# A change to a kernel

A Trainium2 kernel in raw Bass for eight cores. Each change is traced through the code before it is run; then its result is given, and at the end why.

## The inputs

From the reference program:

~~~python
D_MODEL = 1024
BATCH = 16
SEQ = 2048
DEPTH = 1
DEC_BATCH = 8
DEC_SEQ = 2048
PAST_LEN = 128
N_HEADS = 8
HEAD_DIM = 64
V_HEAD_DIM = 2 * HEAD_DIM
QK_WIDTH = 2 * N_HEADS * HEAD_DIM
V_WIDTH = N_HEADS * V_HEAD_DIM
N_FOURIER_GROUPS = 4
FOURIER_GROUP = 128
FOURIER_WIDTH = N_FOURIER_GROUPS * FOURIER_GROUP
IN_WIDTH = 2 * QK_WIDTH + V_WIDTH + FOURIER_WIDTH
N_BRANCHES = 2
D_FF = 4 * D_MODEL
ROPE_THETA = 10000.0
Q_BLOCK = 128
EPS = 1e-6
LAMBDA_STD = 0.1
kernel_name = "gated_diffattn_fnet_encoder"
def setup_inputs(seed: int = 0) -> dict:
    key = jax.random.key(seed)
    ks = jax.random.split(key, 20)
    f32 = jnp.float32
    def nrm(k, shape, scale):
        return jax.random.normal(k, shape, f32) * scale
    def gain(k, shape):
        return 1.0 + 0.02 * jax.random.normal(k, shape, f32)
    L = DEPTH
    return {
        "x_prompt": jax.random.normal(ks[0], (BATCH, SEQ, D_MODEL), f32),
        "x_sample": jax.random.normal(ks[1], (DEC_BATCH, DEC_SEQ, D_MODEL), f32),
        "g_mix": gain(ks[2], (L, D_MODEL)),
        "w_in": nrm(ks[3], (L, D_MODEL, IN_WIDTH), D_MODEL ** -0.5),
        "g_q": gain(ks[4], (L, HEAD_DIM)),
        "g_k": gain(ks[5], (L, HEAD_DIM)),
        "lam_q1": nrm(ks[6], (L, HEAD_DIM), LAMBDA_STD),
        "lam_k1": nrm(ks[7], (L, HEAD_DIM), LAMBDA_STD),
        "lam_q2": nrm(ks[8], (L, HEAD_DIM), LAMBDA_STD),
        "lam_k2": nrm(ks[9], (L, HEAD_DIM), LAMBDA_STD),
        "g_sub": gain(ks[10], (L, V_HEAD_DIM)),
        "w_attn_br": nrm(ks[11], (L, V_WIDTH, D_MODEL), V_WIDTH ** -0.5),
        "w_four_br": nrm(ks[12], (L, FOURIER_WIDTH, D_MODEL), FOURIER_WIDTH ** -0.5),
        "w_gate": nrm(ks[13], (L, D_MODEL, N_BRANCHES * D_MODEL), D_MODEL ** -0.5),
        "b_gate": nrm(ks[14], (L, N_BRANCHES * D_MODEL), 0.02),
        "w_out": nrm(ks[15], (L, D_MODEL, D_MODEL), D_MODEL ** -0.5),
        "g_mlp": gain(ks[16], (L, D_MODEL)),
        "w_up": nrm(ks[17], (L, D_MODEL, D_FF), D_MODEL ** -0.5),
        "w_down": nrm(ks[18], (L, D_FF, D_MODEL), D_FF ** -0.5),
    }
~~~

## The kernel

This version passes the check below. Parts that the changes do not touch are left out, as marked.

~~~python
import math
from contextlib import ExitStack
import numpy as np
import ml_dtypes
import concourse.bass as bass
import concourse.mybir as mybir
from concourse.bass_utils import run_bass_kernel_spmd
F32 = mybir.dt.float32
BF16 = mybir.dt.bfloat16
AF = mybir.ActivationFunctionType
ALU = mybir.AluOpType
AX = mybir.AxisListType
N_CORES = 8
SEQ = 2048
DM = 1024
NSEQ_CORE = 3
NT = SEQ // 128
NTC = SEQ // 512
EPS = 1e-6
LAMBDA_INIT = 0.8 - 0.6 * math.exp(-0.3 * 0)
ENGS = ("pe", "act", "dve", "pool", "sp")
EMBED_WAIT = True
SEM_LAT = 0.12
DMA_LAT = 1.8
DMA_BW = 0.36e6
TABLE_US = 1.3
def hpush(h, x):
    h.append(x)
    i = len(h) - 1
    while i > 0:
        p = (i - 1) // 2
        if h[p] <= x:
            break
        h[i] = h[p]
        i = p
    h[i] = x
# ... lines 37 to 54 left out
class Instr:
    __slots__ = ("eng", "fn", "deps", "is_dma", "sem", "target", "signal", "dur", "stream", "idx", "nbytes", "table", "succ", "npred", "ready", "end", "tag", "t0", "t1", "acc", "st", "why", "desc")
    def __init__(self, eng, fn, is_dma=False):
        self.eng = eng
        self.fn = fn
# ... lines 60 to 64 left out
        self.dur = 0.1
        self.stream = 0
        self.idx = 0
        self.nbytes = 0
        self.table = 0
# ... lines 70 to 78 left out
class Prog:
    def __init__(self, nc, stack):
        self.nc = nc
        self.stack = stack
# ... lines 83 to 89 left out
        for e in ("pe", "act", "dve", "pool"):
            self.eng_sem[e] = stack.enter_context(nc.semaphore("ms_" + e))
        self.dma_sems = {}
        self.slot_last = {}
    def _track(self, ins, reads, writes):
        deps = ins.deps
        for r in reads:
# ... lines 97 to 117 left out
        self.all.append(ins)
    def op(self, eng, fn, reads=(), writes=(), dur=0.1, table=0):
        ins = Instr(eng, fn)
        ins.dur = dur
        ins.table = table
        self._track(ins, reads, writes)
        return ins
    def dma(self, eng, fn, slot, reads=(), writes=(), nbytes=0, dur=0.5, after=()):
        ins = Instr(eng, fn, is_dma=True)
        ins.dur = dur
        ins.nbytes = nbytes
        if slot not in self.dma_sems:
            sem = self.stack.enter_context(self.nc.semaphore("dq%d" % len(self.dma_sems)))
            self.dma_sems[slot] = [sem, 0]
        ent = self.dma_sems[slot]
        ent[1] += 16
        ins.sem, ins.target = ent[0], ent[1]
        last = self.slot_last.get(slot)
        if last is not None:
            ins.deps.append((last, 1))
        self.slot_last[slot] = ins
        for a in after:
            ins.deps.append((a, 0))
        self._track(ins, reads, writes)
        return ins
    @staticmethod
    def _needed(ins, dep, kind):
        if dep.is_dma:
            return True
        if dep.eng == ins.eng and not ins.is_dma:
            return ins.eng != "pe"
        return True
# ... lines 150 to 160 left out
        table = [0]
        dma_free = [0.0]
        def prio(ins):
            if ins.eng == "pe":
                return (0 if ins.stream == 1 else 1, ins.idx)
            if ins.eng == "sp":
                return (0 if ins.nbytes < 0 else 1, ins.idx if ins.stream == 0 else ins.idx)
            return (0 if ins.stream == 0 else 1, ins.idx)
# ... lines 169 to 265 left out
                        elif ins.signal:
                            r.then_inc(ins.sem, 1)
                getattr(block, handles[e])(body)
CELL = 256
WN = 66560
NSLOT = 6
def wvc(lo, n):
    return [("w", c) for c in range(lo // CELL, (lo + n + CELL - 1) // CELL)]
def build_program(nseq, debug=False):
    nc = bass.Bass("TRN2", target_bir_lowering=False)
    def din(name, shape, dt):
        return nc.dram_tensor(name, list(shape), dt, kind="ExternalInput").ap()
    def dscr(name, shape, dt):
        return nc.dram_tensor(name, list(shape), dt, kind="Internal").ap()
# ... lines 280 to 287 left out
    vecs_d = din("vecs", [128, 20], F32)
    gbc_d = din("gbc", [2, 128, 1024], F32)
    gqk_d = din("gqk", [128, 4, 64], F32)
    lams_d = din("lams", [128, 4, 64], F32)
    cmat_d = din("cmat", [128, 3, 128], BF16)
    rope_d = din("rope", [128, 2, 16, 64], F32)
    dft_d = din("dft", [2, 2, 128, 8, 512], BF16)
    zodd_d = din("zodd", [128, 520], BF16)
    y_d = nc.dram_tensor("y", [nseq * SEQ, DM], F32, kind="ExternalOutput").ap()
    wb_gate = dscr("wb_gate", [4, 128, 4096], BF16)
    wb_attn = dscr("wb_attn", [2, 128, 4096], BF16)
    wb_four = dscr("wb_four", [1, 128, 4096], BF16)
    wb_out = dscr("wb_out", [2, 128, 4096], BF16)
    wb_up = dscr("wb_up", [8, 128, 4096], BF16)
    wb_down = dscr("wb_down", [8, 128, 4096], BF16)
    rt_d = dscr("rt", [16, 128, 256], F32)
    h_d = dscr("h", [nseq, 128, 8, SEQ], BF16)
    q_d = dscr("q", [nseq, 8, 128, SEQ], BF16)
    k_d = dscr("k", [nseq, 8, 128, SEQ], BF16)
    v_d = dscr("v", [nseq, 8, 128, SEQ], BF16)
    fr_d = dscr("fr", [nseq, 128, 4, SEQ], BF16)
    o_d = dscr("o", [nseq, 8, 128, SEQ], BF16)
    with ExitStack() as st:
        P = Prog(nc, st)
        def sb(name, shape, dt):
            return st.enter_context(nc.sbuf_tensor("sb_" + name, list(shape), dt))
        pall = st.enter_context(nc.psum_tensor("pall", [128, 8, 512], F32))
        cmat = sb("cmat", [128, 3, 128], BF16)
        zodd = sb("zodd", [128, 520], BF16)
        vecs = sb("vecs", [128, 20], F32)
        sm = sb("sm", [128, 96], F32)
        kb = [sb("kb%d" % i, [128, SEQ], BF16) for i in range(2)]
        vb = [sb("vb%d" % i, [128, SEQ], BF16) for i in range(2)]
        qz = [[sb("qz%d%d" % (i, m), [128, 1024], BF16) for m in range(2)] for i in range(2)]
        p0 = [sb("p0%d" % i, [128, SEQ], BF16) for i in range(3)]
        p1 = [sb("p1%d" % i, [128, SEQ], BF16) for i in range(2)]
        aT = [sb("aT%d" % i, [128, 2, SEQ], BF16) for i in range(3)]
        osb = sb("osb", [128, 512], F32)
        osq = sb("osq", [128, 512], BF16)
        ors = sb("ors", [128, 512], F32)
        oout = [sb("oout%d" % i, [128, 512], BF16) for i in range(2)]
        wr = sb("wr", [128, WN], BF16)
        onesm, ccm, nscm = [cmat[:, i, :] for i in range(3)]
        bg, gsub = vecs[:, 0:16], vecs[:, 16:17]
        epsc = sm[:, 0:1]
        neglam = sm[:, 1:2]
        gsub8 = sm[:, 2:3]
        def wvb(lo, n):
            return wr[:, lo:lo + n]
        def wvf(lo, n):
            return wr[:, lo:lo + n].bitcast(F32)
        def bank(i):
            return pall[:, i, :]
        def bres(i):
            return ("bank", i)
        def MM(out, lhsT, rhs, start, stop, reads, writes, n=512):
            P.op("pe", lambda e: e.matmul(out, lhsT=lhsT, rhs=rhs, start=start, stop=stop), reads, writes, dur=max(0.08, (n / 2.4 + 4) / 960.0))
        def ACT(out, in_, func, reads, writes, n, bias=None, scale=None, accum_out=None):
            kw = {}
            if bias is not None:
                kw["bias"] = bias
            if scale is not None:
                kw["scale"] = scale
            if accum_out is not None:
                kw["accum_out"] = accum_out
            tb = 2 if func == AF.Sigmoid else (1 if func in (AF.Exp, AF.Ln) else 0)
            r_ = P.op("act", lambda e: e.activation(out=out, in_=in_, func=func, **kw), reads, writes,
                      dur=(n + 205) / 1200.0 + (0.1 if accum_out is not None else 0.0), table=tb)
            r_.acc = accum_out is not None
            return r_
        def TT(out, in0, in1, op, reads, writes, n, fast=1, eng="dve"):
            return P.op(eng, lambda e: e.tensor_tensor(out=out, in0=in0, in1=in1, op=op), reads, writes, dur=(n / fast + 150) / 960.0)
        def STT(out, in0, scalar, in1, op0, op1, reads, writes, n):
            return P.op("dve", lambda e: e.scalar_tensor_tensor(out=out, in0=in0, scalar=scalar, in1=in1, op0=op0, op1=op1), reads, writes,
                        dur=(n + 200) / 960.0)
        def CP(out, in_, reads, writes, n, eng="dve"):
            if eng == "act":
                return ACT(out, in_, AF.Copy, reads, writes, n)
            return P.op(eng, lambda e: e.tensor_copy(out=out, in_=in_), reads, writes, dur=(n + 150) / 960.0)
        def DMA(q, out, in_, slot, reads, writes, nbytes, after=()):
            return P.dma(q, lambda e: e.dma_start(out=out, in_=in_), slot, reads=reads, writes=writes, nbytes=nbytes,
                         dur=0.55 if q == "sp" else 1.1, after=after)
        def DTR(out, in_, slot, reads, writes, tiles):
            return P.dma("sp", lambda e: e.dma_start_transpose(out=out, in_=in_), slot, reads=reads, writes=writes,
                         nbytes=-tiles * 5100, dur=0.1 + tiles * 0.019)
        DMA("sp", cmat[:], cmat_d, "c0", [], [("cmat",)], 98304)
        DMA("sp", vecs[:], vecs_d, "c1", [], [("vecs",)], 10240)
        DMA("sp", zodd[:], zodd_d, "c4", [], [("zodd",)], 133120)
        P.op("dve", lambda e: e.memset(epsc, EPS), [], [("sm", "eps")])
        for i in range(2):
            P.op("dve", lambda e, i=i: e.memset(qz[i][0][64:128, :], 0.0), [], [("qz", i, 0)], dur=1.2)
            P.op("dve", lambda e, i=i: e.memset(qz[i][1][0:64, :], 0.0), [], [("qz", i, 1)], dur=1.2)
        SL = 4096
        A_HT = 5 * SL
        HTN = 2064
        A_GB = A_HT + -(-8 * HTN // CELL) * CELL
        A_XA = (A_GB + 2048, A_GB + 4096)
        A_HB = (A_GB + 6144, A_GB + 7168)
        A_RT = (A_GB + 8192, A_GB + 8704)
        A_SQ = A_GB + 9216
        A_ZN = (A_SQ + 1024, A_SQ + 2048)
        A_T1 = A_SQ + 3072
        A_T2 = A_SQ + 4096
        A_QK = (A_SQ + 5120, A_SQ + 5632)
        A_ST = A_SQ + 6144
        A_VS = (A_ST + 8192, A_ST + 10240)
        assert A_VS[1] + 2048 <= WN
        F_E = A_GB
        F_O = F_E + 4096
        F_BS = (F_O + 4096, F_O + 5120)
        F_YC = F_O + 6144
        F_YS = F_YC + 2048
        F_WS = (F_YS + 2048, F_YS + 3072)
        F_FR = F_YS + 4096
        assert F_FR + 8192 <= WN
        D_O = NSLOT * SL
        D_H = D_O + 4096
        D_F = D_H + 4096
        D_MIX = D_F + 2048
        D_UT = D_MIX + 4096
        D_X1 = D_UT + 16384
        D_RL = (D_X1 + 8192, D_X1 + 8704)
        D_H2 = D_O
        D_GB = D_UT + 16384 - 2048
        D_HB = (D_UT + 16384 - 4096, D_UT + 16384 - 3072)
        assert D_RL[1] + 512 <= WN
        lt0 = A_ST
        lam_sb = wvf(lt0, 512).rearrange("p (a b) -> p a b", a=4)
        DMA("sp", lam_sb, lams_d, "c2", [], wvc(lt0, 512), 131072)
        gqk_sb = wvf(lt0 + 512, 512).rearrange("p (a b) -> p a b", a=4)
        DMA("sp", gqk_sb, gqk_d, "c3", [], wvc(lt0 + 512, 512), 131072)
        rp0 = lt0 + 1024
        DMA("sp", wvf(rp0, 4096).rearrange("p (a t n) -> p a t n", a=2, t=16), rope_d, "c5", [], wvc(rp0, 4096), 1048576)
        lt = wvf(A_SQ, 256)
        TT(lt[:, 0:64], lam_sb[:, 0, :], lam_sb[:, 1, :], ALU.mult, wvc(lt0, 512), wvc(A_SQ, 256), 64)
        TT(lt[:, 64:128], lam_sb[:, 2, :], lam_sb[:, 3, :], ALU.mult, wvc(lt0, 512), wvc(A_SQ, 256), 64)
        P.op("dve", lambda e: e.reduce_sum(out=sm[:, 4:5], in_=lt[:, 0:64], axis=AX.X), wvc(A_SQ, 256), [("sm", "l0")])
        P.op("dve", lambda e: e.reduce_sum(out=sm[:, 5:6], in_=lt[:, 64:128], axis=AX.X), wvc(A_SQ, 256), [("sm", "l1")])
        ACT(sm[:, 6:8], sm[:, 4:6], AF.Exp, [("sm", "l0"), ("sm", "l1")], [("sm", "e")], 2)
        TT(sm[:, 8:9], sm[:, 7:8], sm[:, 6:7], ALU.subtract, [("sm", "e")], [("sm", "d")], 1)
        P.op("dve", lambda e: e.tensor_scalar_add(out=neglam, in0=sm[:, 8:9], scalar1=-LAMBDA_INIT), [("sm", "d")], [("neglam",)])
        P.op("dve", lambda e: e.tensor_scalar_mul(out=gsub8, in0=gsub, scalar1=1.0 - LAMBDA_INIT), [("vecs",)], [("gsub8",)])
        rt0 = A_HT
        rts = wvf(rt0, 8192).rearrange("p (t k n) -> p t k n", t=16, k=4)
        rps = wvf(rp0, 4096).rearrange("p (a t n) -> p a t n", a=2, t=16)
        for kk, (which, a) in enumerate(((0, 0), (0, 1), (1, 0), (1, 1))):
            gv = gqk_sb[:, which * 2 + a, :].unsqueeze(1).to_broadcast([128, 16, 64])
            TT(rts[:, :, kk, :], rps[:, a], gv, ALU.mult, wvc(rp0, 4096) + wvc(lt0 + 512, 512), wvc(rt0, 8192), 1024)
        DMA("sp", rt_d.rearrange("t p n -> p t n"), wvf(rt0, 8192).rearrange("p (t n) -> p t n", t=16), "rtw", wvc(rt0, 8192), [("rt",)], 2097152)
        w_in_r = w_in_d.rearrange("(k p) n -> p k n", p=128)
        w_gate_r = w_gate_d.rearrange("(k p) n -> p k n", p=128)
        w_attn_r = w_attn_d.rearrange("(k p) n -> p k n", p=128)
# ... lines 440 to 456 left out
        ncv = [0]
        def convert(n, after):
            for _ in range(n):
                if conv:
                    dst, k, src, res = conv.pop(0)
                    DMA("pool", dst.rearrange("p (k n) -> p k n", k=k), src, ("cv", ncv[0] % 4), [], [res], 1 << 21, after=after)
                    ncv[0] += 1
        slot_n = [0]
        def wload(src, k, reads, q="sp", nslot=NSLOT, after=()):
            b = slot_n[0] % nslot
            slot_n[0] += 1
            dst = wvb(b * SL, SL)
            DMA(q, dst.rearrange("p (k n) -> p k n", k=k), src, ("ws", b, q), reads, wvc(b * SL, SL), 1 << (20 if q == "sp" else 21), after=after)
            return b
        wbn = [0]
        def wbank():
            b = wbn[0] % 3
            wbn[0] += 1
            return b
        def rstd_small(dst, src, reads, tag, scale, n):
            ACT(dst, src, AF.Ln, reads + [("sm", "eps")], [("sml", tag)], n, bias=epsc, scale=scale)
            ACT(dst, dst, AF.Exp, [("sml", tag)], [("smr", tag)], n, scale=-0.5)
        def stage_a(s):
            P.cur = 0
            P.tag = "A%d" % s
# ... lines 482 to 487 left out
            def norm_tile(t):
                i = t % 2
                xa = wvf(A_XA[i], 2048)
                hb = wvb(A_HB[i], 1024)
                c_xa, c_hb = wvc(A_XA[i], 2048), wvc(A_HB[i], 1024)
                DMA("sp", xa, x_d[r0 + t * 128:r0 + (t + 1) * 128, :], ("xa", i), [], c_xa, 524288)
                ACT(hb, xa, AF.Square, c_xa, c_hb + [("ssx", i)], 1024, accum_out=sm[:, 10 + i:11 + i])
                rstd_small(sm[:, 12 + i:13 + i], sm[:, 10 + i:11 + i], [("ssx", i)], ("x", i), 1.0 / DM, 1)
                STT(hb, xa, sm[:, 12 + i:13 + i], wvf(A_GB, 2048), ALU.mult, ALU.mult, c_xa + [("smr", ("x", i))] + wvc(A_GB, 2048), c_hb, 1024)
                DTR(hT[:, :, t * 128:(t + 1) * 128], hb, ("hd", i), c_hb, [("hTt", t)], 64)
            for t in range(NT):
                norm_tile(t)
            for c in range(NTC):
                DMA("sp", h_d[s][:, :, c * 512:(c + 1) * 512], hT[:, :, c * 512:(c + 1) * 512], ("hst", c), [("hTt", 4 * c + i) for i in range(4)],
                    [("h_d", s, c)], 1 << 20)
            def proj(bk, bw, cols):
                for k in range(8):
                    MM(bank(bk), cols(k), wvb(bw * SL + k * 512, 512), k == 0, k == 7, hread + wvc(bw * SL + k * 512, 512), [bres(bk)])
            for ps in range(2):
                bw = {}
                for nm, c0 in (("k", 1024 + ps * 512), ("q", ps * 512), ("v", 2048 + ps * 512)):
                    bw[nm] = wload(w_in_r[:, :, c0:c0 + 512], 8, [], q="pool", nslot=5)
                for t in range(NT):
                    tg, tl = t // 4, t % 4
                    hread = [("hTt", t)]
                    ri = t % 2
                    DMA("sp", wvf(A_RT[ri], 512), rt_d[t], ("rt", ri), [("rt",)], wvc(A_RT[ri], 512), 131072)
                    rt = wvf(A_RT[ri], 512).rearrange("p (k n) -> p k n", k=4)
                    hc = lambda k, t=t: hT[:, k, t * 128:(t + 1) * 128]
                    for wi, nm in enumerate(("k", "q")):
                        bk = wbank()
                        proj(bk, bw[nm], hc)
                        ACT(wvf(A_SQ, 1024), bank(bk), AF.Square, [bres(bk)], wvc(A_SQ, 1024), 512)
                        so = 16 + 8 * wi
                        P.op("dve", lambda e, so=so: e.reduce_sum(out=sm[:, so:so + 8], in_=wvf(A_SQ, 1024).rearrange("p (m d) -> p m d", m=8), axis=AX.X),
                             wvc(A_SQ, 1024), [("ssq", wi)], dur=0.69)
                        rstd_small(sm[:, so + 16:so + 24], sm[:, so:so + 8], [("ssq", wi)], ("q", wi), 1.0 / 64, 8)
                        zn = wvf(A_ZN[wi], 1024)
                        czn = wvc(A_ZN[wi], 1024)
                        rb = sm[:, so + 16:so + 24].unsqueeze(2).to_broadcast([128, 8, 64])
                        TT(zn.rearrange("p (m d) -> p m d", m=8), bank(bk).rearrange("p (m d) -> p m d", m=8), rb, ALU.mult,
                           [bres(bk), ("smr", ("q", wi))], czn, 512)
                        kk = 2 if nm == "k" else 0
                        cg = rt[:, kk, :].unsqueeze(1).to_broadcast([128, 8, 64])
                        TT(wvf(A_T1, 1024).rearrange("p (m d) -> p m d", m=8), zn.rearrange("p (m d) -> p m d", m=8), cg, ALU.mult,
                           czn + wvc(A_RT[ri], 512), wvc(A_T1, 1024), 512)
                        zv = zn.rearrange("p (m d) -> p m d", m=8)
                        t2v = wvf(A_T2, 1024).rearrange("p (m d) -> p m d", m=8)
                        for hf in range(2):
                            sg = rt[:, kk + 1, hf * 32:(hf + 1) * 32].unsqueeze(1).to_broadcast([128, 8, 32])
                            TT(t2v[:, :, hf * 32:(hf + 1) * 32], zv[:, :, (1 - hf) * 32:(2 - hf) * 32], sg, ALU.mult,
                               czn + wvc(A_RT[ri], 512), wvc(A_T2, 1024), 256)
                        TT(wvb(A_QK[wi], 512), wvf(A_T1, 1024), wvf(A_T2, 1024), ALU.add, wvc(A_T1, 1024) + wvc(A_T2, 1024), wvc(A_QK[wi], 512), 512)
                        so_ = A_ST + (wi * 2 + tg % 2) * 2048
                        stg = wvb(so_, 2048).rearrange("p (h t) -> p h t", h=4)
                        DTR(stg[:, :, tl * 128:(tl + 1) * 128], wvb(A_QK[wi], 512), ("qkt", wi), wvc(A_QK[wi], 512), wvc(so_, 2048), 32)
                        if tl == 3:
                            dd = (k_d if nm == "k" else q_d)[s].rearrange("h p t -> p h t")
# ... lines 546 to 548 left out
                    proj(bk, bw["v"], hc)
                    vo = A_VS[tg % 2]
                    vs = wvb(vo, 2048).rearrange("p (h t d) -> p h t d", h=4, t=4)
                    CP(vs[:, :, tl, :], bank(bk).rearrange("p (h d) -> p h d", h=4), [bres(bk)], wvc(vo, 2048), 512, eng="act")
                    if tl == 3:
                        vd = v_d[s].rearrange("h p (t d) -> p h t d", d=128)
                        DMA("sp", vd[:, ps * 4:(ps + 1) * 4, tg * 4:(tg + 1) * 4, :], vs, ("vst", tg % 2), wvc(vo, 2048), [("v_d", s, ps, tg)], 524288)
            bF = wload(w_in_r[:, :, 3072:3584], 8, [], q="pool", nslot=5)
            hAll = [("hTt", t) for t in range(NT)]
            CP(hT[:, :, 2048:2049], hT[:, :, 1024:1025], hAll, [("hx", s)], 8)
            hR = wvb(F_FR, 8192).rearrange("p (k t) -> p k t", k=8)
            for k in range(8):
# ... lines 561 to 611 left out
        gn = [0]
        hn = [0]
        def stage_c(s, half):
            P.cur = 1
            P.tag = "C%d%d" % (s, half)
            for h in range(8):
                hb_ = hn[0] % 2
                hn[0] += 1
                ps = h // 4
                DMA("sp", kb[hb_][:], k_d[s, h], ("kb", hb_), [("k_d", s, ps, tg) for tg in range(4)], [("kb", hb_)], 524288)
                for m in range(2):
                    DMA("sp", qz[hb_][m][64 * m:64 * (m + 1), :], q_d[s, h, 64 * m:64 * (m + 1), half * 1024:(half + 1) * 1024], ("qz", hb_, m),
                        [("q_d", s, ps, half * 2 + i) for i in range(2)], [("qz", hb_, m)], 131072)
                DMA("sp", vb[hb_][:], v_d[s, h], ("vb", hb_), [("v_d", s, ps, tg) for tg in range(4)], [("vb", hb_)], 524288)
                for qt in range(8):
                    r = qn[0] % 3
                    r1 = qn[0] % 2
                    pr = (qn[0] // 2) % 3
                    qn[0] += 1
                    sc = 48 + 8 * r
                    P0, P1 = p0[r], p1[r1]
                    for m in range(2):
                        for j in range(2):
                            sl = 3 + 2 * (un[0] % 2)
                            un[0] += 1
                            for c in range(2):
                                MM(bank(sl + c), qz[hb_][m][:, qt * 128:(qt + 1) * 128], kb[hb_][:, (2 * j + c) * 512:(2 * j + c + 1) * 512], True, True,
                                   [("qz", hb_, m), ("kb", hb_)], [bres(sl + c)])
                            dst = (P0, P1)[m]
                            x_ = ACT(dst[:, j * 1024:(j + 1) * 1024].rearrange("p (a b) -> p a b", a=2), pall[:, sl:sl + 2, :], AF.Exp,
                                     [bres(sl), bres(sl + 1)], [("p", m, (r, r1)[m], j), ("ss", r, m, j)], 1024, scale=0.125,
                                     accum_out=sm[:, sc + 2 * m + j:sc + 2 * m + j + 1])
                    if s == 0 and half == 0 and qt == 0:
                        convert(4, [x_])
                    ssv = sm[:, sc:sc + 4].rearrange("p (m j) -> p m j", j=2)
                    TT(sm[:, sc + 4:sc + 6].unsqueeze(2), ssv[:, :, 0:1], ssv[:, :, 1:2], ALU.add, [("ss", r, m, j) for m in range(2) for j in range(2)],
                       [("s2", r)], 2)
                    P.op("dve", lambda e, sc=sc: e.reciprocal(out=sm[:, sc + 6:sc + 8], in_=sm[:, sc + 4:sc + 6]), [("s2", r)], [("r2", r)], dur=0.18)
                    rp1 = [("p", 1, r1, 0), ("p", 1, r1, 1)]
                    rp0 = [("p", 0, r, 0), ("p", 0, r, 1)]
                    P.op("dve", lambda e, P1=P1, sc=sc: e.tensor_scalar(out=P1[:], in0=P1[:], scalar1=sm[:, sc + 7:sc + 8], scalar2=neglam,
                                                                       op0=ALU.mult, op1=ALU.mult), rp1 + [("r2", r), ("neglam",)], rp1, dur=0.75)
                    STT(P0[:], P0[:], sm[:, sc + 6:sc + 7], P1[:], ALU.mult, ALU.add, rp0 + rp1 + [("r2", r)], rp0, 2048)
                    at = aT[pr][:, qt % 2, :].rearrange("p (k q) -> p k q", k=16)
                    DTR(at, P0[:], ("aT", pr, qt % 2), rp0, [("aT", pr, qt % 2)], 128)
                    if qt % 2 == 1:
                        qq = (qt // 2) % 2
                        av = aT[pr][:].rearrange("p b (k q) -> p b k q", k=16)
                        for kt in range(16):
                            MM(pall[:, 7, qq * 256:(qq + 1) * 256].rearrange("p (b q) -> p b q", b=2), vb[hb_][:, kt * 128:(kt + 1) * 128], av[:, :, kt, :],
                               kt == 0, kt == 15, [("vb", hb_), ("aT", pr, 0), ("aT", pr, 1)], [bres(7)], n=256)
                    if qt % 4 == 3:
                        qc = half * 2 + qt // 4
                        oi = gn[0] % 2
                        gn[0] += 1
                        CP(osb[:], bank(7), [bres(7)], [("osb",)], 512)
                        ACT(osq[:], osb[:], AF.Square, [("osb",)], [("osq",)], 512)
                        MM(bank(7), onesm, osq[:], True, True, [("osq",), ("cmat",)], [bres(7)])
                        ACT(ors[:], bank(7), AF.Ln, [bres(7), ("sm", "eps")], [("ors",)], 512, bias=epsc, scale=1.0)
                        ACT(ors[:], ors[:], AF.Exp, [("ors",)], [("ors",)], 512, scale=-0.5)
                        STT(oout[oi][:], osb[:], gsub8, ors[:], ALU.mult, ALU.mult, [("osb",), ("ors",), ("gsub8",)], [("oout", oi)], 512)
                        DMA("sp", o_d[s, h][:, qc * 512:(qc + 1) * 512], oout[oi][:], ("ost", oi), [("oout", oi)], [("o_d", s, h, qc)], 131072)
        def stage_d(s, c):
            P.cur = 0
            P.tag = "D%d%d" % (s, c)
# ... lines 677 to 686 left out
            def G(gi, j):
                return D_UT + (gi * 8 + j) * 1024
# ... lines 689 to 754 left out
            for ch in range(2):
                bwd = [wload(wb_down[ch * 4 + fq].rearrange("p (k n) -> p k n", k=8), 8, [("wb", "down", ch * 4 + fq)]) for fq in range(4)]
                for tt in range(4):
# ... lines 758 to 762 left out
                    xo = D_X1 + tt * 2048 + ch * 1024
                    TT(wvf(xo, 1024), bank(bk), wvf(xo, 1024), ALU.add, [bres(bk)] + wvc(xo, 1024), wvc(xo, 1024), 512)
            DMA("sp", y_d[r0:r0 + 512, :].rearrange("(t p) d -> p t d", p=128), x1v, "yst", wvc(D_X1, 8192), [("y", s, c)], 1 << 21)
        stage_a(0)
        for s in range(nseq):
            for half in range(2):
                stage_c(s, half)
                if half == 0 and s + 1 < nseq:
                    stage_a(s + 1)
                for c in (half * 2, half * 2 + 1):
                    stage_d(s, c)
        yres = [("y", s, tc) for s in range(nseq) for tc in range(NTC)]
        P.cur = 0
        P.op("sp", lambda e: None, yres, [], dur=0.0)
# ... lines 777 to 779 left out
def _consts():
    bf = ml_dtypes.bfloat16
    onesm = np.full((128, 128), 1.0 / 128, np.float32)
    c = np.arange(128)
    ang = 2.0 * np.pi * ((c[:, None] * c[None, :]) % 128) / 128.0
    cc = np.cos(ang) / np.sqrt(128.0)
    nsc = -np.sin(ang) / np.sqrt(128.0)
    cmat = np.stack([onesm, cc, nsc], axis=1).astype(bf)
    half = 32
    freqs = (np.float32(10000.0) ** (-np.arange(half, dtype=np.float32) * np.float32(2.0) / np.float32(64))).astype(np.float32)
    angs = (np.arange(SEQ, dtype=np.float32)[:, None] * freqs[None, :]).astype(np.float32)
    cos, sin = np.cos(angs).astype(np.float32), np.sin(angs).astype(np.float32)
# ... lines 792 to 799 left out
    zodd = np.zeros((128, 520), np.float32)
# ... lines 801 to 804 left out
_CACHE = {}
def _run(xs, weights, nseq, debug=False):
    if "consts" not in _CACHE:
        _CACHE["consts"] = _consts()
    cmat, rope, dft, zodd = _CACHE["consts"]
# ... lines 810 to 814 left out
    vecs = np.zeros((128, 20), np.float32)
# ... lines 816 to 847 left out
~~~

## The check

Each version is built for the chip and then run in the instruction-level simulator with its race detector on. The run must end, and the outputs must be finite and agree with the reference within bounds. A version can fail by a data race, a semaphore race, a deadlock, NaN or inf, wrong values, a read of memory that it has not written, or a refusal by the build. The simulator fills memory that was never written with NaN and refuses most reads of bytes that still belong to an earlier tile.

## Change 1, to the kernel above

~~~diff
--- before.py
+++ after.py
@@ -266,8 +266,10 @@
                         elif ins.signal:
                             r.then_inc(ins.sem, 1)
                 getattr(block, handles[e])(body)
+ORDER = "A0 C00 A1 D00 D01 C01 D02 D03 C10 A2 D10 D11 C11 D12 D13 C20 D20 D21 C21 D22 D23"
+CONV = (1, 1, 1, 1)
 CELL = 256
-WN = 66560
+WN = 64768
 NSLOT = 6
 def wvc(lo, n):
     return [("w", c) for c in range(lo // CELL, (lo + n + CELL - 1) // CELL)]
@@ -289,7 +291,7 @@
     gbc_d = din("gbc", [2, 128, 1024], F32)
     gqk_d = din("gqk", [128, 4, 64], F32)
     lams_d = din("lams", [128, 4, 64], F32)
-    cmat_d = din("cmat", [128, 3, 128], BF16)
+    cmat_d = din("cmat", [128, 4, 128], BF16)
     rope_d = din("rope", [128, 2, 16, 64], F32)
     dft_d = din("dft", [2, 2, 128, 8, 512], BF16)
     zodd_d = din("zodd", [128, 520], BF16)
@@ -300,6 +302,7 @@
     wb_out = dscr("wb_out", [2, 128, 4096], BF16)
     wb_up = dscr("wb_up", [8, 128, 4096], BF16)
     wb_down = dscr("wb_down", [8, 128, 4096], BF16)
+    wb_in = dscr("wb_in", [7, 128, 4096], BF16)
     rt_d = dscr("rt", [16, 128, 256], F32)
     h_d = dscr("h", [nseq, 128, 8, SEQ], BF16)
     q_d = dscr("q", [nseq, 8, 128, SEQ], BF16)
@@ -312,7 +315,7 @@
         def sb(name, shape, dt):
             return st.enter_context(nc.sbuf_tensor("sb_" + name, list(shape), dt))
         pall = st.enter_context(nc.psum_tensor("pall", [128, 8, 512], F32))
-        cmat = sb("cmat", [128, 3, 128], BF16)
+        cmat = sb("cmat", [128, 4, 128], BF16)
         zodd = sb("zodd", [128, 520], BF16)
         vecs = sb("vecs", [128, 20], F32)
         sm = sb("sm", [128, 96], F32)
@@ -322,12 +325,13 @@
         p0 = [sb("p0%d" % i, [128, SEQ], BF16) for i in range(3)]
         p1 = [sb("p1%d" % i, [128, SEQ], BF16) for i in range(2)]
         aT = [sb("aT%d" % i, [128, 2, SEQ], BF16) for i in range(3)]
+        epsm = sb("epsm", [128, 128], BF16)
+        dg = [sb("dg%d" % i, [128, 4, 128], BF16) for i in range(2)]
         osb = sb("osb", [128, 512], F32)
-        osq = sb("osq", [128, 512], BF16)
         ors = sb("ors", [128, 512], F32)
         oout = [sb("oout%d" % i, [128, 512], BF16) for i in range(2)]
         wr = sb("wr", [128, WN], BF16)
-        onesm, ccm, nscm = [cmat[:, i, :] for i in range(3)]
+        onesm, ccm, nscm, ident = [cmat[:, i, :] for i in range(4)]
         bg, gsub = vecs[:, 0:16], vecs[:, 16:17]
         epsc = sm[:, 0:1]
         neglam = sm[:, 1:2]
@@ -352,11 +356,12 @@
                 kw["accum_out"] = accum_out
             tb = 2 if func == AF.Sigmoid else (1 if func in (AF.Exp, AF.Ln) else 0)
             r_ = P.op("act", lambda e: e.activation(out=out, in_=in_, func=func, **kw), reads, writes,
-                      dur=(n + 205) / 1200.0 + (0.1 if accum_out is not None else 0.0), table=tb)
+                      dur=(n + 205) / 1200.0 + (0.2 if accum_out is not None else 0.0), table=tb)
             r_.acc = accum_out is not None
             return r_
         def TT(out, in0, in1, op, reads, writes, n, fast=1, eng="dve"):
-            return P.op(eng, lambda e: e.tensor_tensor(out=out, in0=in0, in1=in1, op=op), reads, writes, dur=(n / fast + 150) / 960.0)
+            return P.op(eng, lambda e: e.tensor_tensor(out=out, in0=in0, in1=in1, op=op), reads, writes,
+                        dur=1.2 if eng == "pool" else (n / fast + 150) / 960.0)
         def STT(out, in0, scalar, in1, op0, op1, reads, writes, n):
             return P.op("dve", lambda e: e.scalar_tensor_tensor(out=out, in0=in0, scalar=scalar, in1=in1, op0=op0, op1=op1), reads, writes,
                         dur=(n + 200) / 960.0)
@@ -369,11 +374,9 @@
                          dur=0.55 if q == "sp" else 1.1, after=after)
         def DTR(out, in_, slot, reads, writes, tiles):
             return P.dma("sp", lambda e: e.dma_start_transpose(out=out, in_=in_), slot, reads=reads, writes=writes,
-                         nbytes=-tiles * 5100, dur=0.1 + tiles * 0.019)
-        DMA("sp", cmat[:], cmat_d, "c0", [], [("cmat",)], 98304)
-        DMA("sp", vecs[:], vecs_d, "c1", [], [("vecs",)], 10240)
-        DMA("sp", zodd[:], zodd_d, "c4", [], [("zodd",)], 133120)
+                         nbytes=-tiles * 9290, dur=0.6 + tiles * 0.012)
         P.op("dve", lambda e: e.memset(epsc, EPS), [], [("sm", "eps")])
+        P.op("dve", lambda e: e.memset(epsm[:], EPS), [], [("epsm",)])
         for i in range(2):
             P.op("dve", lambda e, i=i: e.memset(qz[i][0][64:128, :], 0.0), [], [("qz", i, 0)], dur=1.2)
             P.op("dve", lambda e, i=i: e.memset(qz[i][1][0:64, :], 0.0), [], [("qz", i, 1)], dur=1.2)
@@ -385,9 +388,8 @@
         A_HB = (A_GB + 6144, A_GB + 7168)
         A_RT = (A_GB + 8192, A_GB + 8704)
         A_SQ = A_GB + 9216
-        A_ZN = (A_SQ + 1024, A_SQ + 2048)
-        A_T1 = A_SQ + 3072
-        A_T2 = A_SQ + 4096
+        A_T1 = (A_SQ + 1024, A_SQ + 2048)
+        A_T2 = (A_SQ + 3072, A_SQ + 4096)
         A_QK = (A_SQ + 5120, A_SQ + 5632)
         A_ST = A_SQ + 6144
         A_VS = (A_ST + 8192, A_ST + 10240)
@@ -411,29 +413,33 @@
         D_GB = D_UT + 16384 - 2048
         D_HB = (D_UT + 16384 - 4096, D_UT + 16384 - 3072)
         assert D_RL[1] + 512 <= WN
-        lt0 = A_ST
-        lam_sb = wvf(lt0, 512).rearrange("p (a b) -> p a b", a=4)
-        DMA("sp", lam_sb, lams_d, "c2", [], wvc(lt0, 512), 131072)
-        gqk_sb = wvf(lt0 + 512, 512).rearrange("p (a b) -> p a b", a=4)
-        DMA("sp", gqk_sb, gqk_d, "c3", [], wvc(lt0 + 512, 512), 131072)
-        rp0 = lt0 + 1024
-        DMA("sp", wvf(rp0, 4096).rearrange("p (a t n) -> p a t n", a=2, t=16), rope_d, "c5", [], wvc(rp0, 4096), 1048576)
-        lt = wvf(A_SQ, 256)
-        TT(lt[:, 0:64], lam_sb[:, 0, :], lam_sb[:, 1, :], ALU.mult, wvc(lt0, 512), wvc(A_SQ, 256), 64)
-        TT(lt[:, 64:128], lam_sb[:, 2, :], lam_sb[:, 3, :], ALU.mult, wvc(lt0, 512), wvc(A_SQ, 256), 64)
-        P.op("dve", lambda e: e.reduce_sum(out=sm[:, 4:5], in_=lt[:, 0:64], axis=AX.X), wvc(A_SQ, 256), [("sm", "l0")])
-        P.op("dve", lambda e: e.reduce_sum(out=sm[:, 5:6], in_=lt[:, 64:128], axis=AX.X), wvc(A_SQ, 256), [("sm", "l1")])
-        ACT(sm[:, 6:8], sm[:, 4:6], AF.Exp, [("sm", "l0"), ("sm", "l1")], [("sm", "e")], 2)
-        TT(sm[:, 8:9], sm[:, 7:8], sm[:, 6:7], ALU.subtract, [("sm", "e")], [("sm", "d")], 1)
-        P.op("dve", lambda e: e.tensor_scalar_add(out=neglam, in0=sm[:, 8:9], scalar1=-LAMBDA_INIT), [("sm", "d")], [("neglam",)])
-        P.op("dve", lambda e: e.tensor_scalar_mul(out=gsub8, in0=gsub, scalar1=1.0 - LAMBDA_INIT), [("vecs",)], [("gsub8",)])
-        rt0 = A_HT
-        rts = wvf(rt0, 8192).rearrange("p (t k n) -> p t k n", t=16, k=4)
-        rps = wvf(rp0, 4096).rearrange("p (a t n) -> p a t n", a=2, t=16)
-        for kk, (which, a) in enumerate(((0, 0), (0, 1), (1, 0), (1, 1))):
-            gv = gqk_sb[:, which * 2 + a, :].unsqueeze(1).to_broadcast([128, 16, 64])
-            TT(rts[:, :, kk, :], rps[:, a], gv, ALU.mult, wvc(rp0, 4096) + wvc(lt0 + 512, 512), wvc(rt0, 8192), 1024)
-        DMA("sp", rt_d.rearrange("t p n -> p t n"), wvf(rt0, 8192).rearrange("p (t n) -> p t n", t=16), "rtw", wvc(rt0, 8192), [("rt",)], 2097152)
+        def setup():
+            DMA("sp", cmat[:], cmat_d, "c0", [], [("cmat",)], 98304)
+            DMA("sp", vecs[:], vecs_d, "c1", [], [("vecs",)], 10240)
+            DMA("sp", zodd[:], zodd_d, "c4", [], [("zodd",)], 133120)
+            lt0 = A_ST
+            lam_sb = wvf(lt0, 512).rearrange("p (a b) -> p a b", a=4)
+            DMA("sp", lam_sb, lams_d, "c2", [], wvc(lt0, 512), 131072)
+            gqk_sb = wvf(lt0 + 512, 512).rearrange("p (a b) -> p a b", a=4)
+            DMA("sp", gqk_sb, gqk_d, "c3", [], wvc(lt0 + 512, 512), 131072)
+            rp0 = lt0 + 1024
+            DMA("sp", wvf(rp0, 4096).rearrange("p (a t n) -> p a t n", a=2, t=16), rope_d, "c5", [], wvc(rp0, 4096), 1048576)
+            lt = wvf(A_SQ, 256)
+            TT(lt[:, 0:64], lam_sb[:, 0, :], lam_sb[:, 1, :], ALU.mult, wvc(lt0, 512), wvc(A_SQ, 256), 64)
+            TT(lt[:, 64:128], lam_sb[:, 2, :], lam_sb[:, 3, :], ALU.mult, wvc(lt0, 512), wvc(A_SQ, 256), 64)
+            P.op("dve", lambda e: e.reduce_sum(out=sm[:, 4:5], in_=lt[:, 0:64], axis=AX.X), wvc(A_SQ, 256), [("sm", "l0")])
+            P.op("dve", lambda e: e.reduce_sum(out=sm[:, 5:6], in_=lt[:, 64:128], axis=AX.X), wvc(A_SQ, 256), [("sm", "l1")])
+            ACT(sm[:, 6:8], sm[:, 4:6], AF.Exp, [("sm", "l0"), ("sm", "l1")], [("sm", "e")], 2)
+            TT(sm[:, 8:9], sm[:, 7:8], sm[:, 6:7], ALU.subtract, [("sm", "e")], [("sm", "d")], 1)
+            P.op("dve", lambda e: e.tensor_scalar_add(out=neglam, in0=sm[:, 8:9], scalar1=-LAMBDA_INIT), [("sm", "d")], [("neglam",)])
+            P.op("dve", lambda e: e.tensor_scalar_mul(out=gsub8, in0=gsub, scalar1=1.0 - LAMBDA_INIT), [("vecs",)], [("gsub8",)])
+            rt0 = 3 * SL
+            rts = wvf(rt0, 8192).rearrange("p (t k n) -> p t k n", t=16, k=4)
+            rps = wvf(rp0, 4096).rearrange("p (a t n) -> p a t n", a=2, t=16)
+            for kk, (which, a) in enumerate(((0, 0), (0, 1), (1, 0), (1, 1))):
+                gv = gqk_sb[:, which * 2 + a, :].unsqueeze(1).to_broadcast([128, 16, 64])
+                TT(rts[:, :, kk, :], rps[:, a], gv, ALU.mult, wvc(rp0, 4096) + wvc(lt0 + 512, 512), wvc(rt0, 8192), 1024)
+            DMA("sp", rt_d.rearrange("t p n -> p t n"), wvf(rt0, 8192).rearrange("p (t n) -> p t n", t=16), "rtw", wvc(rt0, 8192), [("rt",)], 2097152)
         w_in_r = w_in_d.rearrange("(k p) n -> p k n", p=128)
         w_gate_r = w_gate_d.rearrange("(k p) n -> p k n", p=128)
         w_attn_r = w_attn_d.rearrange("(k p) n -> p k n", p=128)
@@ -474,8 +480,8 @@
             wbn[0] += 1
             return b
         def rstd_small(dst, src, reads, tag, scale, n):
-            ACT(dst, src, AF.Ln, reads + [("sm", "eps")], [("sml", tag)], n, bias=epsc, scale=scale)
-            ACT(dst, dst, AF.Exp, [("sml", tag)], [("smr", tag)], n, scale=-0.5)
+            ACT(dst, src, AF.Ln, reads + [("sm", "eps")], [("smr", tag)], n, bias=epsc, scale=scale)
+            ACT(dst, dst, AF.Exp, [("smr", tag)], [("smr", tag)], n, scale=-0.5)
         def stage_a(s):
             P.cur = 0
             P.tag = "A%d" % s
@@ -494,19 +500,29 @@
                 ACT(hb, xa, AF.Square, c_xa, c_hb + [("ssx", i)], 1024, accum_out=sm[:, 10 + i:11 + i])
                 rstd_small(sm[:, 12 + i:13 + i], sm[:, 10 + i:11 + i], [("ssx", i)], ("x", i), 1.0 / DM, 1)
                 STT(hb, xa, sm[:, 12 + i:13 + i], wvf(A_GB, 2048), ALU.mult, ALU.mult, c_xa + [("smr", ("x", i))] + wvc(A_GB, 2048), c_hb, 1024)
-                DTR(hT[:, :, t * 128:(t + 1) * 128], hb, ("hd", i), c_hb, [("hTt", t)], 64)
+                return DTR(hT[:, :, t * 128:(t + 1) * 128], hb, ("hd", i), c_hb, [("hTt", t)], 64)
+            marks = []
             for t in range(NT):
-                norm_tile(t)
+                marks.append(norm_tile(t))
+                if s == 0 and t == 1:
+                    setup()
             for c in range(NTC):
                 DMA("sp", h_d[s][:, :, c * 512:(c + 1) * 512], hT[:, :, c * 512:(c + 1) * 512], ("hst", c), [("hTt", 4 * c + i) for i in range(4)],
                     [("h_d", s, c)], 1 << 20)
+            def wload_in(j, after=()):
+                if s > 0:
+                    return wload(wb_in[j].rearrange("p (k n) -> p k n", k=8), 8, [("wbin", j)], nslot=5)
+                b = wload(w_in_r[:, :, j * 512:(j + 1) * 512], 8, [], q="pool", nslot=5, after=after)
+                DMA("sp", wb_in[j], wvb(b * SL, SL), ("wis", j % 2), wvc(b * SL, SL), [("wbin", j)], 1 << 20)
+                return b
             def proj(bk, bw, cols):
                 for k in range(8):
                     MM(bank(bk), cols(k), wvb(bw * SL + k * 512, 512), k == 0, k == 7, hread + wvc(bw * SL + k * 512, 512), [bres(bk)])
+            nq = {"k": 0, "q": 0, "v": 2}
             for ps in range(2):
                 bw = {}
                 for nm, c0 in (("k", 1024 + ps * 512), ("q", ps * 512), ("v", 2048 + ps * 512)):
-                    bw[nm] = wload(w_in_r[:, :, c0:c0 + 512], 8, [], q="pool", nslot=5)
+                    bw[nm] = wload_in(c0 // 512, (marks[4 + nq[nm]],) if ps else ((marks[nq[nm]],) if nm != "k" else ()))
                 for t in range(NT):
                     tg, tl = t // 4, t % 4
                     hread = [("hTt", t)]
@@ -521,23 +537,20 @@
                         so = 16 + 8 * wi
                         P.op("dve", lambda e, so=so: e.reduce_sum(out=sm[:, so:so + 8], in_=wvf(A_SQ, 1024).rearrange("p (m d) -> p m d", m=8), axis=AX.X),
                              wvc(A_SQ, 1024), [("ssq", wi)], dur=0.69)
+                        kk = 2 if nm == "k" else 0
+                        t1, t2 = wvf(A_T1[wi], 1024), wvf(A_T2[wi], 1024)
+                        ct1, ct2 = wvc(A_T1[wi], 1024), wvc(A_T2[wi], 1024)
+                        zn = bank(bk)
+                        cg = rt[:, kk, :].unsqueeze(1).to_broadcast([128, 8, 64])
+                        TT(t1.rearrange("p (m d) -> p m d", m=8), zn.rearrange("p (m d) -> p m d", m=8), cg, ALU.mult, [bres(bk)] + wvc(A_RT[ri], 512), ct1, 512)
+                        z4 = zn.rearrange("p (m h d) -> p m h d", m=8, h=2)[:, :, ::-1, :]
+                        sg = rt[:, kk + 1, :].rearrange("p (h d) -> p h d", h=2).unsqueeze(1).to_broadcast([128, 8, 2, 32])
+                        TT(t2.rearrange("p (m h d) -> p m h d", m=8, h=2), z4, sg, ALU.mult, [bres(bk)] + wvc(A_RT[ri], 512), ct2, 512)
+                        TT(t1, t1, t2, ALU.add, ct1 + ct2, ct1, 512, eng="pool")
                         rstd_small(sm[:, so + 16:so + 24], sm[:, so:so + 8], [("ssq", wi)], ("q", wi), 1.0 / 64, 8)
-                        zn = wvf(A_ZN[wi], 1024)
-                        czn = wvc(A_ZN[wi], 1024)
                         rb = sm[:, so + 16:so + 24].unsqueeze(2).to_broadcast([128, 8, 64])
-                        TT(zn.rearrange("p (m d) -> p m d", m=8), bank(bk).rearrange("p (m d) -> p m d", m=8), rb, ALU.mult,
-                           [bres(bk), ("smr", ("q", wi))], czn, 512)
-                        kk = 2 if nm == "k" else 0
-                        cg = rt[:, kk, :].unsqueeze(1).to_broadcast([128, 8, 64])
-                        TT(wvf(A_T1, 1024).rearrange("p (m d) -> p m d", m=8), zn.rearrange("p (m d) -> p m d", m=8), cg, ALU.mult,
-                           czn + wvc(A_RT[ri], 512), wvc(A_T1, 1024), 512)
-                        zv = zn.rearrange("p (m d) -> p m d", m=8)
-                        t2v = wvf(A_T2, 1024).rearrange("p (m d) -> p m d", m=8)
-                        for hf in range(2):
-                            sg = rt[:, kk + 1, hf * 32:(hf + 1) * 32].unsqueeze(1).to_broadcast([128, 8, 32])
-                            TT(t2v[:, :, hf * 32:(hf + 1) * 32], zv[:, :, (1 - hf) * 32:(2 - hf) * 32], sg, ALU.mult,
-                               czn + wvc(A_RT[ri], 512), wvc(A_T2, 1024), 256)
-                        TT(wvb(A_QK[wi], 512), wvf(A_T1, 1024), wvf(A_T2, 1024), ALU.add, wvc(A_T1, 1024) + wvc(A_T2, 1024), wvc(A_QK[wi], 512), 512)
+                        TT(wvb(A_QK[wi], 512).rearrange("p (m d) -> p m d", m=8), t1.rearrange("p (m d) -> p m d", m=8), rb, ALU.mult,
+                           ct1 + [("smr", ("q", wi))], wvc(A_QK[wi], 512), 512)
                         so_ = A_ST + (wi * 2 + tg % 2) * 2048
                         stg = wvb(so_, 2048).rearrange("p (h t) -> p h t", h=4)
                         DTR(stg[:, :, tl * 128:(tl + 1) * 128], wvb(A_QK[wi], 512), ("qkt", wi), wvc(A_QK[wi], 512), wvc(so_, 2048), 32)
@@ -549,11 +562,13 @@
                     proj(bk, bw["v"], hc)
                     vo = A_VS[tg % 2]
                     vs = wvb(vo, 2048).rearrange("p (h t d) -> p h t d", h=4, t=4)
-                    CP(vs[:, :, tl, :], bank(bk).rearrange("p (h d) -> p h d", h=4), [bres(bk)], wvc(vo, 2048), 512, eng="act")
+                    x_ = CP(vs[:, :, tl, :], bank(bk).rearrange("p (h d) -> p h d", h=4), [bres(bk)], wvc(vo, 2048), 512, eng="act")
+                    if s == 1:
+                        convert(CONV[2 + ps], [x_])
                     if tl == 3:
                         vd = v_d[s].rearrange("h p (t d) -> p h t d", d=128)
                         DMA("sp", vd[:, ps * 4:(ps + 1) * 4, tg * 4:(tg + 1) * 4, :], vs, ("vst", tg % 2), wvc(vo, 2048), [("v_d", s, ps, tg)], 524288)
-            bF = wload(w_in_r[:, :, 3072:3584], 8, [], q="pool", nslot=5)
+            bF = wload_in(6)
             hAll = [("hTt", t) for t in range(NT)]
             CP(hT[:, :, 2048:2049], hT[:, :, 1024:1025], hAll, [("hx", s)], 8)
             hR = wvb(F_FR, 8192).rearrange("p (k t) -> p k t", k=8)
@@ -641,17 +656,22 @@
                             x_ = ACT(dst[:, j * 1024:(j + 1) * 1024].rearrange("p (a b) -> p a b", a=2), pall[:, sl:sl + 2, :], AF.Exp,
                                      [bres(sl), bres(sl + 1)], [("p", m, (r, r1)[m], j), ("ss", r, m, j)], 1024, scale=0.125,
                                      accum_out=sm[:, sc + 2 * m + j:sc + 2 * m + j + 1])
-                    if s == 0 and half == 0 and qt == 0:
-                        convert(4, [x_])
+                    if s == 0 and half == 0 and qt % 4 == 0:
+                        convert(CONV[qt // 4], [x_])
                     ssv = sm[:, sc:sc + 4].rearrange("p (m j) -> p m j", j=2)
                     TT(sm[:, sc + 4:sc + 6].unsqueeze(2), ssv[:, :, 0:1], ssv[:, :, 1:2], ALU.add, [("ss", r, m, j) for m in range(2) for j in range(2)],
                        [("s2", r)], 2)
-                    P.op("dve", lambda e, sc=sc: e.reciprocal(out=sm[:, sc + 6:sc + 8], in_=sm[:, sc + 4:sc + 6]), [("s2", r)], [("r2", r)], dur=0.18)
+                    P.op("dve", lambda e, sc=sc: e.reciprocal(out=sm[:, sc + 6:sc + 7], in_=sm[:, sc + 5:sc + 6]), [("s2", r)], [("r2", r)], dur=0.18)
+                    P.op("dve", lambda e, sc=sc: e.tensor_scalar(out=sm[:, sc + 7:sc + 8], in0=sm[:, sc + 6:sc + 7], scalar1=sm[:, sc + 4:sc + 5], scalar2=neglam,
+                                                                op0=ALU.mult, op1=ALU.mult), [("s2", r), ("r2", r), ("neglam",)], [("c2", r)], dur=0.18)
                     rp1 = [("p", 1, r1, 0), ("p", 1, r1, 1)]
                     rp0 = [("p", 0, r, 0), ("p", 0, r, 1)]
-                    P.op("dve", lambda e, P1=P1, sc=sc: e.tensor_scalar(out=P1[:], in0=P1[:], scalar1=sm[:, sc + 7:sc + 8], scalar2=neglam,
-                                                                       op0=ALU.mult, op1=ALU.mult), rp1 + [("r2", r), ("neglam",)], rp1, dur=0.75)
-                    STT(P0[:], P0[:], sm[:, sc + 6:sc + 7], P1[:], ALU.mult, ALU.add, rp0 + rp1 + [("r2", r)], rp0, 2048)
+                    P.op("dve", lambda e, P1=P1, sc=sc: e.tensor_scalar_mul(out=P1[:], in0=P1[:], scalar1=sm[:, sc + 7:sc + 8]),
+                         rp1 + [("c2", r)], rp1, dur=0.8)
+                    TT(P0[:], P0[:], P1[:], ALU.add, rp0 + rp1, rp0, 2048, fast=2)
+                    g2 = gn[0] % 2
+                    P.op("dve", lambda e, sc=sc, g2=g2, qi=qt % 4: e.tensor_scalar(out=dg[g2][:, qi, :], in0=ident, scalar1=sm[:, sc + 4:sc + 5], scalar2=sm[:, sc + 4:sc + 5],
+                                                                                 op0=ALU.mult, op1=ALU.mult), [("s2", r), ("cmat",)], [("dg", g2, qt % 4)], dur=0.2)
                     at = aT[pr][:, qt % 2, :].rearrange("p (k q) -> p k q", k=16)
                     DTR(at, P0[:], ("aT", pr, qt % 2), rp0, [("aT", pr, qt % 2)], 128)
                     if qt % 2 == 1:
@@ -665,9 +685,11 @@
                         oi = gn[0] % 2
                         gn[0] += 1
                         CP(osb[:], bank(7), [bres(7)], [("osb",)], 512)
-                        ACT(osq[:], osb[:], AF.Square, [("osb",)], [("osq",)], 512)
-                        MM(bank(7), onesm, osq[:], True, True, [("osq",), ("cmat",)], [bres(7)])
-                        ACT(ors[:], bank(7), AF.Ln, [bres(7), ("sm", "eps")], [("ors",)], 512, bias=epsc, scale=1.0)
+                        ACT(oout[oi][:], osb[:], AF.Square, [("osb",)], [("oout", oi)], 512)
+                        MM(bank(7), onesm, oout[oi][:], True, False, [("oout", oi), ("cmat",)], [bres(7)])
+                        for qi in range(4):
+                            MM(pall[:, 7, qi * 128:(qi + 1) * 128], epsm[:], dg[oi][:, qi, :], False, qi == 3, [("dg", oi, qi), ("epsm",)], [bres(7)], n=128)
+                        ACT(ors[:], bank(7), AF.Ln, [bres(7)], [("ors",)], 512)
                         ACT(ors[:], ors[:], AF.Exp, [("ors",)], [("ors",)], 512, scale=-0.5)
                         STT(oout[oi][:], osb[:], gsub8, ors[:], ALU.mult, ALU.mult, [("osb",), ("ors",), ("gsub8",)], [("oout", oi)], 512)
                         DMA("sp", o_d[s, h][:, qc * 512:(qc + 1) * 512], oout[oi][:], ("ost", oi), [("oout", oi)], [("o_d", s, h, qc)], 131072)
@@ -763,14 +785,9 @@
                     xo = D_X1 + tt * 2048 + ch * 1024
                     TT(wvf(xo, 1024), bank(bk), wvf(xo, 1024), ALU.add, [bres(bk)] + wvc(xo, 1024), wvc(xo, 1024), 512)
             DMA("sp", y_d[r0:r0 + 512, :].rearrange("(t p) d -> p t d", p=128), x1v, "yst", wvc(D_X1, 8192), [("y", s, c)], 1 << 21)
-        stage_a(0)
-        for s in range(nseq):
-            for half in range(2):
-                stage_c(s, half)
-                if half == 0 and s + 1 < nseq:
-                    stage_a(s + 1)
-                for c in (half * 2, half * 2 + 1):
-                    stage_d(s, c)
+        for tok in ORDER.split():
+            f = {"A": stage_a, "C": stage_c, "D": stage_d}[tok[0]]
+            f(*[int(x) for x in tok[1:]])
         yres = [("y", s, tc) for s in range(nseq) for tc in range(NTC)]
         P.cur = 0
         P.op("sp", lambda e: None, yres, [], dur=0.0)
@@ -784,7 +801,7 @@
     ang = 2.0 * np.pi * ((c[:, None] * c[None, :]) % 128) / 128.0
     cc = np.cos(ang) / np.sqrt(128.0)
     nsc = -np.sin(ang) / np.sqrt(128.0)
-    cmat = np.stack([onesm, cc, nsc], axis=1).astype(bf)
+    cmat = np.stack([onesm, cc, nsc, np.eye(128, dtype=np.float32)], axis=1).astype(bf)
     half = 32
     freqs = (np.float32(10000.0) ** (-np.arange(half, dtype=np.float32) * np.float32(2.0) / np.float32(64))).astype(np.float32)
     angs = (np.arange(SEQ, dtype=np.float32)[:, None] * freqs[None, :]).astype(np.float32)
~~~

### Trace

**1. The diff in order.**
- `ORDER` and `CONV` are new. `WN` goes from 66560 to 64768.
- `cmat` grows to four matrices. `wb_in` is a new DRAM scratch of seven slabs. `epsm` and `dg` are new; `osq` goes.
- `dur` values change; these are cost-model figures.
- The constant loads move into `setup()`, called inside `stage_a(0)` after tile 1. `rt0` moves from `A_HT` to `3 * SL`.
- `A_ZN` goes; `A_T1` and `A_T2` become pairs.
- `rstd_small` uses one name, `smr`.
- `wload_in` caches the weights. The rotary part reads PSUM directly and adds on Pool.
- `convert` is spread out.
- Stage C leaves the softmax unnormalised by s0 and corrects epsilon through `dg`.
- The stage loop becomes a token list.

**2. Space.** `A_HT` = 20480 and 8*2064 = 16512 rounds to 16640, so `A_GB` = 37120, `A_SQ` = 46336 and `A_ST` = 52480. `A_VS[1]` = 62720, and +2048 = 64768, exactly `WN`. `F_FR` + 8192 = 61696. `D_UT` = 38912, `D_X1` = 55296, `D_RL[1]` + 512 = 64512. All asserts hold. Bytes per partition: cmat +256, epsm +256, dg +2048, osq -1024, wr -3584, a net -2048. Space shrinks.

**3. Does `setup()` overwrite live bytes?** Tiles 0 and 1 have already been recorded as writing hT under `("hTt", t)`, not under cells. `rt0` = 12288 runs to 20480, ending exactly where `A_HT` begins. The rope table takes 53504 to 57600, inside `A_ST`'s staging and away from `A_XA`, `A_HB` and `A_GB`. Later users, weight slots 3 and 4 in `ps` = 1 and the staging tiles, name the same `wvc` cells. `epsc` is set before `stage_a(0)`. `cmat`, `vecs`, `neglam` and `gsub8` are recorded before stage C, and `("rt",)` before the t loop. The handover in lines 482 to 487 is left out.

**4. `wload_in`.** The indices are k: 2, 3; q: 0, 1; v: 4, 5; F: 6, matching seven slabs. For s = 0 the Pool queue loads the slot, then SP stores it with `wvc(b * SL, SL)` as read and `("wbin", j)` as write; s > 0 reads `("wbin", j)`. Slots run 0, 1, 2, then 3, 4, 0, then 1; reuse of slot 0 is ordered by cells. The largest mark is `marks[6]` of 16. Closed.

**5. Are all converted weights ready for D00?** The scratch slabs number 4+2+1+2+8+8 = 25. C00 pops one at qt 0 and one at qt 4 over 8 heads, which is 16. A1 pops one per t, so the last nine go at t = 0 to 8 of `ps` = 0. D00 comes after A1 in `ORDER`. With three sequences the token list equals the old loop's order: A0 C00 A1 D00 D01 C01 D02 D03 C10 A2, and so on.

**6. Rotary values and operands.** The old code wrote t2 half 0 from z half 1 times sine half 0. Now `[:, :, ::-1, :]` takes half 1 first, with `sg` unreversed: the same pairing. The scale `rb` is per head and row, so applying it after the rotation is equal. Free dims are m, h, d: three, with h stepping -32 elements along the partition. Each TT takes one PSUM input and one SBUF input, within the Trainium skill's PSUM page's limit for VectorE. The Pool add reads and writes only t1 and t2, in SBUF. Its waits come from `ct1` and `ct2`, and the following DVE multiply waits for it through `ct1`; `eng_sem` has a "pool" entry. Whether the builder takes a negative slice is not shown by a printed line.

**7. Two engines on one bank.** Formerly the DVE read of `bank(bk)` needed `smr`, hence the Square had finished. Now `TT(t1..., ...)` reads `[bres(bk)]` and the rt cells only, while ACT's Square also reads `[bres(bk)]`. Both can be ready when `proj` ends, unless `_track` orders two readers of a bank. Is that a fault? The Trainium skill's PSUM page says that read against read from two engines on one bank and quadrant collides on silicon. Whether `_track` orders two readers of a `("bank", i)` name is in lines 97 to 117, left out. So this is a real doubt. No bytes are written by either reader, so an ordinary memory race does not arise; the next `proj` into that bank writes `bres(bk)` and follows both readers.

**8. `rstd_small`.** Ln now writes `smr`, so it also waits for earlier readers of that column; Exp reads and rewrites the same name. Stronger than before.

**9. Stage C algebra.** With s0 in column sc+4 and s1 in sc+5, the reciprocal gives 1/s1 in sc+6, and sc+7 becomes s0/s1*neglam. P1 is scaled by it and added to P0, so the result is s0 times the old one. The norm needs mean(o'^2) + eps*s0^2. `dg[k, qi, q]` is s0^2 on the diagonal; `epsm` sums it over k as EPS*s0_q^2 for every output row. Column qi*128+q of bank 7 is the query order written by `qq*256` and `b`. Values agree; s0 stays finite, since normalised q and k bound the score near 8 and exp(8) is about 3000. The bf16 square has the same relative rounding as `osq`.

**10. Names in stage C.** `c2` is read by the P1 scaling; `s2`, `r2` and `c2` each have a writer ahead of their reads. Columns for r = 2 end at 71, within 96. `g2` is taken from `gn[0]` before it is incremented, and `oi` is the same value at qt 3 and 7, so `dg[oi]` has all four blocks. The third group reuses block 0 behind the first group's matmul, via `("dg", g2, qi)`.

**11. Accumulation in bank 7.** The matmul on `oout[oi]` starts with True, so it clears the bank's bits and sets all 512 columns; four 128-column matmuls with False add. `bres(7)` in each write set keeps them in sequence. Both operands are bf16. Does `oout[oi]` as a square buffer clash? Square follows the `ost` DMA's read of two groups earlier, and the final STT follows the matmul's read, all through `("oout", oi)`. Ln has no bias and its input is above zero.

**12. Deadlock.** Every new edge points to an instruction recorded earlier, `marks` and `x_` included, so no printed edge forms a cycle. The scheduler body is left out.

**13. Weighing.** No certain failure stands. The riskiest new access is DVE's direct bank read beside the ACT Square. Its bytes are closed against the next writer by `[bres(bk)]`, but mutual exclusion of the two readers is not shown; that is the chief route to failure, as a bank conflict. The negative slice is second. A pass is the likelier forecast.

Verdict before the run: it passes the check (chance of passing: 66 in 100).

### Result

The version passed the check.

## Why change 1 passed

A near version failed with a data race:

~~~text
RaceCondition: Single-core race (core 0)
READ(sb_sm) without proper synchronization with prior op WRITE(sb_sm) which is Activation instruction #43, but this READ is only synchronized with Activation instructions through #42.
Prior Instruction I-20391 : ACT Activation wait:S[ms_dve]>=40 out=[dt.float32@sb_sm_set+40:[[96, 128], [1, 8]]] in=[dt.float32@sb_sm_set+24:[[96, 128], [1, 8]], dt.float32@sb_sm_set:[[96, 128], [1, 1]], 0.015625, 0] func=ActivationFunctionType.Ln  update:S[ms_act]++1
[cut]
~~~

From that version to this one:

~~~diff
--- before.py
+++ after.py
@@ -268,5 +268,5 @@
                 getattr(block, handles[e])(body)
 ORDER = "A0 C00 A1 D00 D01 C01 D02 D03 C10 A2 D10 D11 C11 D12 D13 C20 D20 D21 C21 D22 D23"
-CONV = (1, 1, 2, 1)
+CONV = (1, 1, 1, 1)
 CELL = 256
 WN = 64768
@@ -481,6 +481,6 @@
             return b
         def rstd_small(dst, src, reads, tag, scale, n):
-            ACT(dst, src, AF.Ln, reads + [("sm", "eps")], [("sml", tag)], n, bias=epsc, scale=scale)
-            ACT(dst, dst, AF.Exp, [("sml", tag)], [("smr", tag)], n, scale=-0.5)
+            ACT(dst, src, AF.Ln, reads + [("sm", "eps")], [("smr", tag)], n, bias=epsc, scale=scale)
+            ACT(dst, dst, AF.Exp, [("smr", tag)], [("smr", tag)], n, scale=-0.5)
         def stage_a(s):
             P.cur = 0
@@ -563,5 +563,7 @@
                     vo = A_VS[tg % 2]
                     vs = wvb(vo, 2048).rearrange("p (h t d) -> p h t d", h=4, t=4)
-                    CP(vs[:, :, tl, :], bank(bk).rearrange("p (h d) -> p h d", h=4), [bres(bk)], wvc(vo, 2048), 512, eng="act")
+                    x_ = CP(vs[:, :, tl, :], bank(bk).rearrange("p (h d) -> p h d", h=4), [bres(bk)], wvc(vo, 2048), 512, eng="act")
+                    if s == 1:
+                        convert(CONV[2 + ps], [x_])
                     if tl == 3:
                         vd = v_d[s].rearrange("h p (t d) -> p h t d", d=128)
@@ -655,6 +657,6 @@
                                      [bres(sl), bres(sl + 1)], [("p", m, (r, r1)[m], j), ("ss", r, m, j)], 1024, scale=0.125,
                                      accum_out=sm[:, sc + 2 * m + j:sc + 2 * m + j + 1])
-                    if s == 0 and qt % 4 == 0:
-                        convert(CONV[half * 2 + qt // 4], [x_])
+                    if s == 0 and half == 0 and qt % 4 == 0:
+                        convert(CONV[qt // 4], [x_])
                     ssv = sm[:, sc:sc + 4].rearrange("p (m j) -> p m j", j=2)
                     TT(sm[:, sc + 4:sc + 6].unsqueeze(2), ssv[:, :, 0:1], ssv[:, :, 1:2], ALU.add, [("ss", r, m, j) for m in range(2) for j in range(2)],
~~~

In the near version Ln wrote `("sml", tag)` but Exp's write and the reader of the result used `("smr", tag)`, though both activations write the same `dst` bytes. So nothing made the next tile's Ln wait for the earlier `rb` multiply.

The kernel before the change was shielded by the bank: its `rb` multiply also read `bank(bk)`, so the next projection into that bank waited for it, and Square, `reduce_sum` and Ln followed. This takes one bank per projection kind in each t; the third `wbank()` call lies in left-out lines.

Change 1 frees the bank with the two rotary reads and moves the `rb` multiply behind the Pool add. Only the label `smr` on Ln now orders it behind that reader.

The message names an Ln writing eight floats at `sb_sm_set+40` (`so` = 24, the q case) after `ms_dve` >= 40, and a read synchronized only through #42. The reader is cut; likely the previous tile's DVE multiply, which could then take the new Ln value. The two `rstd_small` lines are the cure of this race; the other lines that differ move weight conversions from C01 to A1, ahead of D00, and touch no column of `sm`. The rule comes from the code's names, and the message shows the missing order; the body of `_track` is left out.

The trace in hindsight. Step 8 decided it: "it also waits for earlier readers of that column". It stopped short: steps 6 and 7 never note that dropping the bank read from the `rb` multiply removed the old protection, so the rename is necessary, not merely "Stronger than before". 

Step 5 assumes the conversion list built in left-out lines; steps 7 and 12 rest on the unseen `_track` and scheduler. The pass settles that the builder takes the reversed slice of step 6. Step 7's bank doubt was ACT and DVE reading one bank together. The PSUM page says such reads collide on trn2; whether these are ordered is not printed, and no chip run is shown.

To carry over. When a change drops a buffer from an instruction's read list or moves that reader later, find which other waits that buffer supplied, and check that in-place steps on the same bytes share one tracking name.
